# A change to a kernel

A Trainium2 kernel in Tile for eight cores. Each change is traced through the code before it is run; then its result is given, and at the end why.

## The inputs

From the reference program:

~~~python
D_MODEL = 1024
BATCH = 1
SEQ = 1024
DEPTH = 1
GRID_W = 64
CTX_LEN = 256
HEAD_DIM = 64
A_HEADS = 8
A_KV_HEADS = 2
A_GROUPS = A_HEADS // A_KV_HEADS
B_HEADS = 8
B_KV_HEADS = 2
B_GROUPS = B_HEADS // B_KV_HEADS
WINDOW = 128
BLOCK = 128
ROPE_THETA = 10000.0
D_FF = 2816
CONV_WIDTH = 3
LN_EPS = 1e-5
QK_EPS = 1e-6
N_MOD = 6
DEEPNORM_ALPHA = (2.0 * DEPTH) ** 0.25
DEEPNORM_BETA = (8.0 * DEPTH) ** -0.25
OFF_QA = 0
OFF_KA = OFF_QA + A_HEADS * HEAD_DIM
OFF_VA = OFF_KA + A_KV_HEADS * HEAD_DIM
OFF_QB = OFF_VA + A_KV_HEADS * HEAD_DIM
OFF_KB = OFF_QB + B_HEADS * HEAD_DIM
OFF_VB = OFF_KB + B_KV_HEADS * HEAD_DIM
OFF_GA = OFF_VB + B_KV_HEADS * HEAD_DIM
OFF_GB = OFF_GA + D_MODEL
IN_COLS = OFF_GB + D_MODEL
kernel_name = "hybrid_window_axial_gqa_convffn_dit_layer"
_drawn_inputs = setup_float32
def setup_float32(seed: int = 0) -> dict:
    key = jax.random.key(0)
    ks = jax.random.split(key, 24)
    f32 = jnp.float32
    def normal(k, shape, scale):
        return jax.random.normal(k, shape, f32) * scale
    L = DEPTH
    return {
        "x": normal(ks[0], (BATCH, SEQ, D_MODEL), 1.0),
        "c": normal(ks[1], (BATCH, D_MODEL), 1.0),
        "ctx": normal(ks[2], (BATCH, CTX_LEN, D_MODEL), 1.0),
        "c_ctx": normal(ks[3], (D_MODEL,), 1.0),
        "w_mod": normal(ks[4], (L, D_MODEL, N_MOD * D_MODEL), 0.5 * D_MODEL ** -0.5),
        "b_mod": normal(ks[5], (L, N_MOD * D_MODEL), 0.02),
        "w_in": normal(ks[6], (L, D_MODEL, IN_COLS), D_MODEL ** -0.5),
        "b_in": normal(ks[7], (L, IN_COLS), 0.02),
        "attn_sink": normal(ks[8], (L, A_HEADS), 0.5),
        "q_norm_g": 1.0 + normal(ks[9], (L, HEAD_DIM), 0.05),
        "k_norm_g": 1.0 + normal(ks[10], (L, HEAD_DIM), 0.05),
        "w_branch_a": normal(ks[11], (L, A_HEADS * HEAD_DIM, D_MODEL), (A_HEADS * HEAD_DIM) ** -0.5),
        "w_branch_b": normal(ks[12], (L, B_HEADS * HEAD_DIM, D_MODEL), (B_HEADS * HEAD_DIM) ** -0.5),
        "w_out": normal(ks[13], (L, D_MODEL, D_MODEL), DEEPNORM_BETA * D_MODEL ** -0.5),
        "ln1_g": 1.0 + normal(ks[14], (L, D_MODEL), 0.05),
        "ln1_b": normal(ks[15], (L, D_MODEL), 0.02),
        "w_up": normal(ks[16], (L, D_MODEL, 2 * D_FF), D_MODEL ** -0.5),
        "conv_w": normal(ks[17], (L, CONV_WIDTH, 2 * D_FF), CONV_WIDTH ** -0.5),
        "conv_b": normal(ks[18], (L, 2 * D_FF), 0.02),
        "w_down": normal(ks[19], (L, D_FF, D_MODEL), DEEPNORM_BETA * D_FF ** -0.5),
        "ln2_g": 1.0 + normal(ks[20], (L, D_MODEL), 0.05),
        "ln2_b": normal(ks[21], (L, D_MODEL), 0.02),
    }
def setup_float32(seed=0):
    import zlib
    import numpy as np
    out = dict(_drawn_inputs(seed))
    spreads = {}
    factors = {'ctx': 8.0,
     'c_ctx': 4.175,
     'b_mod': 6.204,
     'b_in': 8.0,
     'attn_sink': 8.0,
     'q_norm_g': 8.0,
     'k_norm_g': 8.0,
     'w_branch_a': 3.036,
     'ln1_b': 2.857,
     'conv_b': 8.0,
     'ln2_b': 2.756}
    for name, (base, spread) in spreads.items():
        noise = np.random.default_rng([zlib.crc32(name.encode()), seed]).standard_normal(out[name].shape)
        drawn = base * np.exp(spread * noise) if base else spread * noise
        out[name] = jnp.asarray(drawn.astype(out[name].dtype))
    for name, factor in factors.items():
        out[name] = (out[name] * factor).astype(out[name].dtype)
    return out
def setup_inputs():
    return {k: jnp.asarray(v).astype(jnp.bfloat16) for k, v in setup_float32(0).items()}
~~~

## The kernel

This version passes the check below. Parts that the changes do not touch are left out, as marked.

~~~python
from contextlib import ExitStack
import ml_dtypes
import numpy as np
import concourse.bass as bass
import concourse.tile as tile
from concourse import mybir
from concourse.libnrt import PhysicalAddress, get_dma_mask_from_physical, logical_to_physical_core_id
F32 = mybir.dt.float32
F16 = mybir.dt.float16
BF16 = mybir.dt.bfloat16
ACT = mybir.ActivationFunctionType
ALU = mybir.AluOpType
AX = mybir.AxisListType
NC = 8
P = 128
D = 1024
KT = 8
FF = 2816
NFF = FF // P
CX = 32
NT = P + CX
ALPHA = 2.0 ** 0.25
LN_EPS = 1e-5
QK_EPS = 1e-6
NEG = -1.0e30
VO, CK, CV, SLOT = 256, 386, 450, 482
WIN = 386
DEPTH = 4
ALLCORES = ("core_a", "core_b", "hbm")
def input_shard_spec():
    return {
        "x": (None, ALLCORES, None),
        "ctx": (None, ALLCORES, None),
        "c": (None, ALLCORES),
        "c_ctx": (ALLCORES,),
        "w_mod": (None, ALLCORES, None),
    }
def _tables():
# ... lines 39 to 42 left out
    cos = np.cos(ang).astype(np.float16).reshape(P, NC, P).transpose(1, 0, 2)
# ... lines 44 to 50 left out
    rope = np.concatenate([cos, sin, sel.reshape(NC, P, 2 * NC)], axis=2)
# ... lines 52 to 57 left out
        pm = prev if c > 0 else full
# ... lines 59 to 68 left out
    cst = np.concatenate([eye, -eye, rot, blk], axis=1).astype(np.float16)
    return rope.reshape(NC * P, -1), masks.reshape(NC * P, 4 * P), cst
def kernel(tc, ins, outs):
    nc = tc.nc
    pid = nc.partition_id()
    with tc.manual_schedule():
        _layer(tc, ins, outs[0], pid)
def _layer(tc, ins, out, pid):
# ... lines 77 to 79 left out
    rope_d = nc.inline_tensor(rope_np, name="rope_tab")
    mask_d = nc.inline_tensor(mask_np, name="mask_tab")
    cst_d = nc.inline_tensor(cst_np, name="cst_tab")
    x, ctx = ins["x"][0], ins["ctx"][0]
    w_mod, w_in = ins["w_mod"][0], ins["w_in"][0]
    w_up, w_down = ins["w_up"][0], ins["w_down"][0]
    def kp(ap):
        return ap.rearrange("(k p) c -> p k c", p=P)
    with ExitStack() as es:
        cp = es.enter_context(tc.sbuf_pool(name="cp", bufs=1))
        wp = es.enter_context(tc.sbuf_pool(name="wp", bufs=1))
        up = es.enter_context(tc.sbuf_pool(name="up", bufs=4))
        ap_ = es.enter_context(tc.sbuf_pool(name="ap", bufs=1))
        tp = es.enter_context(tc.sbuf_pool(name="tp", bufs=2))
        ps = es.enter_context(tc.psum_pool(name="ps", bufs=3))
        def st(shape=(P, 512), dt=F32):
            return ps.tile(list(shape), dt, name="st")
        def ob(shape=(P, 512), dt=F32):
            return ps.tile(list(shape), dt, name="ob", bufs=2)
        def mb_(shape=(P, 512), dt=F32):
            return ps.tile(list(shape), dt, name="mb")
        def order(inst, earlier, sync=False):
            for e_ in earlier:
                cls = mybir.DependencyClass.Sync if sync else mybir.DependencyClass.NoSync
                tc.add_manual_dep(inst.ins, e_.ins.name,
                                  mybir.DependencyInfo(cls, mybir.DependencyReason.DATA), reason="issue order")
            return inst
        SP, AQ = nc.sync, nc.scalar
        bulk = []
        def load(dst, src):
            i_ = SP.dma_start(out=dst, in_=src)
            if len(bulk) >= DEPTH:
                order(i_, [bulk[-DEPTH]], sync=True)
            bulk.append(i_)
            return i_
        class Gather:
            def __init__(self, *dsts):
                self.dsts, self.n = dsts, 0
                self.cm = tc.collective(replica_groups=groups, shared_outs=list(dsts), sems=len(dsts))
                self.cc = self.cm.__enter__()
            def send(self, dst, src):
                sem = self.cc.sems[self.n]
                inc = self.cc.remote_dma_broadcast_einops(dst, src, remote_sem=sem, repeat="R p f -> S p R f")
                self.cc.wait_inc(sem, inc, acquire=[self.dsts[self.n]])
                self.n += 1
                if self.n == len(self.dsts):
                    self.cm.__exit__(None, None, None)
        mall = cp.tile([P, NC, 32], F32, name="mall")
        ga = Gather(mall[:])
        cc2 = cp.tile([P, 2], BF16, name="cc2")
        AQ.dma_start(out=cc2[:, 0:1], in_=ins["c"].rearrange("o p -> p o"))
        AQ.dma_start(out=cc2[:, 1:2], in_=ins["c_ctx"].rearrange("(p o) -> p o", o=1))
        wm1 = up.tile([P, 2048], BF16, name="wup")
        for h in range(2):
            load(wm1[:, h * 1024:(h + 1) * 1024], w_mod[:, h * 1024:(h + 1) * 1024])
        cst = cp.tile([P, 4 * P], F16, name="cst")
        AQ.dma_start(out=cst[:], in_=cst_d[:, :])
        i16, ni16, rotm = cst[:, 0:P], cst[:, P:2 * P], cst[:, 2 * P:3 * P]
        rowsb = cp.tile([48, P], BF16, name="rowsb")
        AQ.dma_start(out=rowsb[:], in_=ins["b_mod"][0].rearrange("(k p) -> k p", p=P))
        xn = ap_.tile([P, D], BF16, name="xn")
        load(xn[:], x[:, :])
        cn = ap_.tile([CX, D], BF16, name="cn")
        load(cn[:], ctx[:, :])
        rows2 = cp.tile([54, P], BF16, name="rows2")
        b_in = ins["b_in"]
        SP.dma_start(out=rows2[0:28, :], in_=b_in[0].rearrange("(k p) -> k p", p=P))
        for r0, n_ in ((44, "q_norm_g"), (45, "k_norm_g")):
            SP.dma_start(out=rows2[r0:r0 + 1, :].rearrange("o (j d) -> o j d", j=2),
                         in_=ins[n_][:, :].unsqueeze(1).broadcast_to([1, 2, 64]))
        wkv = up.tile([P, KT, 2, 256], BF16, name="wup")
        wa = wp.tile([P, KT, 2, 512], BF16, name="wA")
        load(wkv[:, :, 1, :], kp(w_in)[:, :, 1280:1536])
        load(wkv[:, :, 0, :], kp(w_in)[:, :, 512:768])
        rope = cp.tile([P, 2 * P + 16], F16, name="rope")
        SP.dma_start(out=rope[:], in_=rope_d[bass.ds(pid * P, P), :])
        vb = cp.tile([P, 2, P], BF16, name="vb")
        SP.dma_start(out=vb[:, 0, :], in_=b_in[:, 640:768].broadcast_to([P, P]))
        SP.dma_start(out=vb[:, 1, :], in_=b_in[:, 1408:1536].broadcast_to([P, P]))
        for br, c0 in ((0, 768), (1, 0)):
            for h in range(2):
                load(wa[:, h * 4:(h + 1) * 4, br, :], kp(w_in)[:, h * 4:(h + 1) * 4, c0:c0 + 512])
        wg = wp.tile([P, KT, 2048], BF16, name="wB")
        def load_gate(h):
            return load(wg[:, :, h * 256:(h + 1) * 256], kp(w_in)[:, :, 1536 + h * 256:1792 + h * 256])
        ksrc = [ap_.tile([P, SLOT], F16, name="ksrc%d" % br) for br in range(2)]
        kall2 = ap_.tile([P, 2, NC, SLOT], F16, name="kall")
        kall = [kall2[:, br] for br in range(2)]
        vctx = ap_.tile([P, 2, 4, 65], F16, name="vctx")
        qall = ap_.tile([P, 2, 2, 4, P], F16, name="qall")
        mz = ap_.tile([P, 16, 65], F16, name="mz")
        vs = []
        for br in range(2):
            nc.vector.memset(ksrc[br][:], 0.0)
            for b_, n_ in ((0, P), (CK, CX)):
                nc.vector.memset(ksrc[br][64:65, b_:b_ + n_], 1.0)
                nc.vector.memset(ksrc[br][0:1, b_ + n_:b_ + 2 * n_], 1.0)
            vs.append(ksrc[br][:, VO:CK].rearrange("p (h c) -> p h c", c=65))
            nc.vector.memset(vs[br][:, :, 64:65], 1.0)
        nc.vector.memset(qall[:], 0.0)
        nc.vector.memset(mz[:], 0.0)
        epsq = cp.tile([P, 1], F32, name="epsq")
        nc.vector.memset(epsq[:], QK_EPS)
        epsz = cp.tile([P, 1], F32, name="epsz")
        nc.vector.memset(epsz[:], LN_EPS / ALPHA ** 2)
        epsl = cp.tile([P, 1], F32, name="epsl")
        nc.vector.memset(epsl[:], LN_EPS)
        onD = cp.tile([P, P], BF16, name="onD")
# ... lines 188 to 190 left out
        ib = cp.tile([P, P], BF16, name="ib")
        nc.gpsimd.tensor_copy(ib[:], i16)
        def warm(n, tile_, rhs):
            for _ in range(n):
                nc.tensor.matmul(tile_, onD[:], rhs, start=True, stop=True)
        nc.scalar.preload_act_table_set("natural_log_exp_and_others")
        th = cp.tile([P, 2], F32, name="th")
        nc.scalar.activation(th[:], cc2[:], ACT.Exp, scale=-1.0)
        AQ.dma_start(out=rows2[28:36, :], in_=ins["ln1_g"][0].rearrange("(k p) -> k p", p=P))
        AQ.dma_start(out=rows2[36:44, :], in_=ins["ln1_b"][0].rearrange("(k p) -> k p", p=P))
        for r0, c0 in ((46, 768), (50, 0)):
            AQ.dma_start(out=rows2[r0:r0 + 4, :].rearrange("j (g d) -> j g d", g=2),
                         in_=b_in[0, c0:c0 + 512].rearrange("(g j d) -> j g d", g=2, j=4))
        nc.vector.tensor_scalar(th[:], th[:], 1.0, None, ALU.add)
        nc.vector.reciprocal(th[:], th[:])
        sc = cp.tile([P, 2], F16, name="sc")
        nc.vector.tensor_tensor(sc[:], th[:], cc2[:], ALU.mult)
        pm = ob((P, 16, 2))
        for t in range(16):
            nc.tensor.matmul(pm[:, t, :], wm1[:, t * P:(t + 1) * P], sc[:], start=True, stop=True)
        msend = cp.tile([P, 32], F32, name="msend")
        nc.vector.tensor_copy(msend[:], pm[:].rearrange("p t c -> p (t c)"))
        ga.send(mall[:], msend[:])
        ga = Gather(kall[0], kall[1])
        xT = ap_.tile([P, KT, NT], F16, name="xT")
        tx = mb_((P, KT * P), BF16)
        for k in range(KT):
            nc.tensor.transpose(tx[:, k * P:(k + 1) * P], xn[:, k * P:(k + 1) * P], ib[:])
        nc.scalar.copy(xT[:, :, 0:P], tx[:].rearrange("p (k t) -> p k t", k=KT))
        tcx = mb_((P, KT * CX), BF16)
        for k in range(KT):
            nc.tensor.transpose(tcx[:, k * CX:(k + 1) * CX], cn[:, k * P:(k + 1) * P], ib[0:CX, 0:CX])
        nc.vector.tensor_copy(xT[:, :, P:NT], tcx[:].rearrange("p (k t) -> p k t", k=KT))
        tb = st((P, 48), BF16)
        nc.tensor.transpose(tb[:], rowsb[:], ib[0:48, 0:48])
        bmod = cp.tile([P, 48], F32, name="bmod")
        nc.vector.tensor_copy(bmod[:], tb[:])
        for b0 in (8, 32):
            nc.vector.tensor_scalar(bmod[:, b0:b0 + 8], bmod[:, b0:b0 + 8], 1.0, None, ALU.add)
        warm(5, st()[:], mz[:].rearrange("p a b -> p (a b)")[:, 0:512])
        t5 = st((P, 54), BF16)
        nc.tensor.transpose(t5[:], rows2[:], ib[0:54, 0:54])
        mod1 = cp.tile([P, 16, 2], F32, name="mod1")
        nc.vector.tensor_reduce(mod1[:].rearrange("p t c -> p (t c)"), mall[:].rearrange("p r f -> p f r"), AX.X, ALU.add)
        nc.vector.tensor_tensor(mod1[:], mod1[:], bmod[:, 0:16].unsqueeze(2).broadcast_to([P, 16, 2]), ALU.add)
        hT = ap_.tile([P, KT, NT], F16, name="hT")
        hct = tp.tile([P, KT, CX], F32, name="varp", bufs=1)
        nc.gpsimd.tensor_tensor(hct[:], xT[:, :, P:NT], mod1[:, 8:16, 1:2].broadcast_to([P, KT, CX]), ALU.mult)
        nc.gpsimd.tensor_tensor(hT[:, :, P:NT], hct[:], mod1[:, 0:8, 1:2].broadcast_to([P, KT, CX]), ALU.add)
        for k in range(KT):
# ... lines 241 to 248 left out
        vec = cp.tile([P, 54], F32, name="vec")
        nc.vector.tensor_copy(vec[:], t5[:])
        bin_, l1g, l1b = vec[:, 0:28], vec[:, 28:36], vec[:, 36:44]
        bq = vec[:, 46:54].rearrange("p (b j) -> p b j", b=2)
        cos, sin = rope[:, 0:P], rope[:, P:2 * P]
        cosg = cp.tile([P, 2, P], F16, name="cosg")
        rotg = cp.tile([P, 2, P], F16, name="rotg")
        def gains(j):
            nc.vector.tensor_scalar(rotg[:, j, :], rotm, vec[:, 44 + j:45 + j], None, ALU.mult)
            nc.vector.tensor_scalar(cosg[:, j, :], cos, vec[:, 44 + j:45 + j], None, ALU.mult)
# ... lines 259 to 261 left out
        kt = tp.tile([P, 2, NT], F16, name="kt", bufs=1)
        sqk = tp.tile([P, NT], BF16, name="sqq", bufs=1)
        vk = tp.tile([P, NT], F32, name="varp", bufs=1)
        rk = tp.tile([P, NT], F16, name="rstd", bufs=1)
        ka, kb = tp.tile([P, 2, P], F16, name="ra"), tp.tile([P, 2, P], F16, name="rb")
        halves = ((0, slice(0, 64)), (1, slice(64, P)))
        def k_mm(br):
            for k in range(KT):
                nc.tensor.matmul(pk[br][:, 0:P], wkv[:, k, 1 - br, 0:P], hx[:, k, :], start=(k == 0), stop=(k == KT - 1))
            for k in range(KT):
                nc.tensor.matmul(pk[br][:, P:NT], wkv[:, k, 1 - br, 0:P], hc[:, k, :], start=(k == 0), stop=(k == KT - 1))
        def vc_mm(br):
            for k in range(KT):
                nc.tensor.matmul(pvc[:, br, :], wkv[:, k, 1 - br, P:256], hc[:, k, :], start=(k == 0), stop=(k == KT - 1))
        def v_out(br):
            nc.vector.tensor_tensor(vs[br][:, :, 0:64], pv[:, (1 - br) * P:(2 - br) * P].rearrange("p (h c) -> p h c", c=64),
                                    vb[:, 1 - br, :].rearrange("p (h c) -> p h c", c=64), ALU.add)
            b_ = 11 if br == 0 else 5
            nc.scalar.activation(ksrc[br][:, CV:CV + CX], pvc[:, br, :], ACT.Identity, bias=bin_[:, b_:b_ + 1])
# ... lines 281 to 290 left out
        for br in range(2):
            vc_mm(br)
        k_mm(1)
        nc.vector.tensor_tensor(ka[:, 0, :], kt[:, 0, 0:P], cosg[:, 1, :], ALU.mult)
        nc.vector.tensor_tensor(kb[:, 0, :], rpb[:], sin, ALU.mult)
        nc.vector.tensor_tensor(ka[:, 0, :], ka[:, 0, :], kb[:, 0, :], ALU.add)
        v_out(0)
        for g, s in halves:
            nc.vector.tensor_tensor(ksrc[0][s, g * P:(g + 1) * P], ka[s, 0, :], rk[s, 0:P], ALU.mult)
            klast = nc.vector.scalar_tensor_tensor(ksrc[0][s, CK + g * CX:CK + (g + 1) * CX], kt[s, 0, P:NT],
                                                   vec[s, 45:46], rk[s, P:NT], ALU.mult, ALU.mult)
        ga.send(kall[0], ksrc[0][:])
        nc.vector.tensor_scalar(kt[:, 1, :], pk[1][:], bin_[:, 4:5], None, ALU.add)
        nc.tensor.matmul(rpa[:], rotm, kt[:, 1, 0:P], start=True, stop=True)
        nc.vector.tensor_tensor(ka[:, 1, :], kt[:, 1, 0:P], cos, ALU.mult)
        for g, s in halves:
            nc.scalar.copy(ksrc[1][s, CK + g * CX:CK + (g + 1) * CX], kt[s, 1, P:NT])
        v_out(1)
        nc.vector.tensor_tensor(kb[:, 1, :], rpa[:], sin, ALU.mult)
        for g, s in halves:
            nc.vector.tensor_tensor(ksrc[1][s, g * P:(g + 1) * P], ka[s, 1, :], kb[s, 1, :], ALU.add)
        ga.send(kall[1], ksrc[1][:])
        order(load_gate(4), [klast], sync=True)
        for h in (5, 6, 7, 0, 1, 2, 3):
            load_gate(h)
        wm2 = up.tile([P, 4096], BF16, name="wup")
        for h in range(2):
            load(wm2[:, h * 2048:(h + 1) * 2048], w_mod[:, 2048 + h * 2048:4096 + h * 2048])
        mask = cp.tile([P, 4, P], BF16, name="mask")
        SP.dma_start(out=mask[:], in_=mask_d[bass.ds(pid * P, P), :])
        sinkb = cp.tile([P, 8], BF16, name="sinkb")
        SP.dma_start(out=sinkb[:], in_=ins["attn_sink"][:, :].broadcast_to([P, 8]))
        rows3 = cp.tile([P, 2, P], BF16, name="rows3")
        cwr = ins["conv_w"][0].rearrange("t (k p) -> (t k) p", p=P)
        SP.dma_start(out=rows3[0:88, 0, :], in_=cwr[0:88, :])
        SP.dma_start(out=rows3[0:44, 1, :], in_=cwr[88:132, :])
        SP.dma_start(out=rows3[44:88, 1, :], in_=ins["conv_b"][0].rearrange("(k p) -> k p", p=P))
        wba = wp.tile([P, 4, D], BF16, name="wba")
        wbb = wp.tile([P, 4, D], BF16, name="wbb")
        wo = wp.tile([P, KT, D], BF16, name="wo")
        for w_, n_ in ((wbb, "w_branch_b"), (wba, "w_branch_a")):
            for h in range(2):
                load(w_[:, h * 2:h * 2 + 2], kp(ins[n_][0])[:, h * 2:h * 2 + 2])
        for h in range(4):
            load(wo[:, h * 2:h * 2 + 2], kp(ins["w_out"][0])[:, h * 2:h * 2 + 2])
        gains(0)
        hbg = cp.tile([P, 16], F32, name="hbg")
        nc.vector.tensor_scalar(hbg[:], vec[:, 12:28], 0.5, None, ALU.mult)
        f2 = lambda z: z.rearrange("p j t -> p (j t)")
        tg = ap_.tile([P, 16, P], F16, name="tg")
        def gate_mm(dst, m):
            for k in range(KT):
                nc.tensor.matmul(dst, wg[:, k, m * P:(m + 1) * P], hx[:, k, :], start=(k == 0), stop=(k == KT - 1))
        def gate_act(src, m):
            nc.scalar.activation(tg[:, m, :], src, ACT.Tanh, scale=0.5, bias=hbg[:, m:m + 1])
        qts = []
        for br in range(2):
            pq = ob()
            wv = wa[:, :, br, :].rearrange("p k (g j d) -> p k j g d", g=2, j=4)
            for j in range(4):
                for k in range(KT):
                    for g in range(2):
                        nc.tensor.matmul(pq[g * 64:(g + 1) * 64, j * P:(j + 1) * P], wv[:, k, j, g, :], hx[:, k, :],
                                         start=(k == 0), stop=(k == KT - 1))
            qt = tp.tile([P, 512], F16, name="qt")
            for j in range(4):
                nc.scalar.activation(qt[:, j * P:(j + 1) * P], pq[:, j * P:(j + 1) * P], ACT.Identity,
                                     bias=bq[:, br, j:j + 1])
            if br == 0:
                sqq = tp.tile([P, 512], BF16, name="sqq", bufs=1)
                nc.scalar.activation(sqq[:], qt[:], ACT.Square)
            qts.append(qt)
        v3 = lambda z: z.rearrange("p (j t) -> p j t", j=4)
        ssq, rpq = st(), st()
        nc.tensor.matmul(ssq[:], cst[:, 3 * P:4 * P], sqq[:], start=True, stop=True)
        vq = tp.tile([P, 512], F32, name="varp", bufs=1)
        rq = tp.tile([P, 512], F16, name="rstd", bufs=1)
        nc.scalar.activation(vq[:], ssq[:], ACT.Ln, bias=epsq[:])
        rqi = nc.scalar.activation(rq[:], vq[:], ACT.Exp, scale=-0.5)
        nc.scalar.preload_act_table_set("exp_and_others")
        for br in range(2):
            ct, rt = ((cosg[:, 0, :], rotg[:, 0, :]), (cos, rotm))[br]
            if br == 1:
                rpq = st()
            nc.tensor.matmul(rpq[:], rt, qts[br][:], start=True, stop=True)
            a = tp.tile([P, 512], F16, name="ra")
            b = tp.tile([P, 512], F16, name="rb")
            nc.vector.tensor_tensor(v3(a[:]), v3(qts[br][:]), ct.unsqueeze(1).broadcast_to([P, 4, P]), ALU.mult)
            nc.vector.tensor_tensor(v3(b[:]), v3(rpq[:]), sin.unsqueeze(1).broadcast_to([P, 4, P]), ALU.mult)
            if br == 0:
                nc.vector.tensor_tensor(a[:], a[:], b[:], ALU.add)
            for g in range(2):
                s = slice(g * 64, g * 64 + 64)
                if br == 0:
                    nc.vector.tensor_tensor(f2(qa[br][g][s]), a[s, :], rq[s, :], ALU.mult)
                else:
                    nc.vector.tensor_tensor(f2(qa[br][g][s]), a[s, :], b[s, :], ALU.add)
        shp = [P, KT, 2, 256]
        chunks = []
        def load_up(ch, w_):
            for gv in range(2):
                load(w_[:, :, gv, :], kp(w_up)[:, :, gv * FF + ch * 256:gv * FF + (ch + 1) * 256])
            chunks.append(w_)
        load_up(0, up.tile(shp, BF16, name="wup"))
        wu3 = wp.tile([P, 3] + shp[1:], BF16, name="wA")
        for ch in range(1, 4):
            load_up(ch, wu3[:, ch - 1])
        for ch in range(4, 6):
            load_up(ch, up.tile(shp, BF16, name="wup"))
        mall2 = cp.tile([P, NC, 32], F32, name="mall2")
        ga = Gather(mall2[:])
        kwin = ap_.tile([P, 2, WIN], F16, name="kwin")
        for n, off in ((0, 7), (1, 1)):
            nc.gpsimd.dma_start(out=kwin[:, n, :], in_=kall[1][:, bass.ds((pid + off) % 8, 1), 0:WIN])
        kcx = [ap_.tile([P, 3, 2 * P], F16, name="kcx%d" % br) for br in range(2)]
        spread = lambda br: (kcx[br][:].rearrange("p c (r t) -> p c r t", t=CX),
                             kall[br][:, :, CK:SLOT].rearrange("p r (c t) -> p c r t", t=CX))
        nc.scalar.copy(*spread(0))
        nc.gpsimd.tensor_copy(*spread(1))
        mx = cp.tile([P, 8, 3], F32, name="mx")
        oT = ap_.tile([P, 8, P], F16, name="oT")
        on = ap_.tile([P, 2, 8, 64], F16, name="on")
        den = cp.tile([P, 2, 8], F32, name="den")
        sink = cp.tile([P, 8], F32, name="sink")
        sk8 = cp.tile([P, 8], F32, name="sk8")
        def rows(br, g):
            pr = ob((P, 4, P))
            row = 64 if g == 0 else 0
            for j in range(4):
                nc.tensor.matmul(pr[0:65, j, :], mz[:, br * 8 + g * 4 + j, :], ni16, start=True, stop=True)
            nc.scalar.copy(qa[br][g][row:row + 1], pr[row:row + 1])
        def max_b(g):
            q_ = qa[0][g]
            hs = slice(g * 4, g * 4 + 4)
            for j in range(4):
                for h in range(2):
                    pt = mb_()
                    nc.tensor.matmul(pt[:], q_[:, j, :], kall[0][:, h * 4:(h + 1) * 4, g * P:(g + 1) * P], start=True, stop=True)
                    nc.vector.tensor_reduce(mx[:, g * 4 + j, h:h + 1], pt[:], AX.X, ALU.max)
                    yield
            for jj in range(2):
                pt = mb_((P, 2, 256))
                for j in range(2):
                    nc.tensor.matmul(pt[:, j, :], q_[:, jj * 2 + j, :], kcx[0][:, g, :], start=True, stop=True)
                nc.vector.tensor_reduce(mx[:, g * 4 + jj * 2:g * 4 + jj * 2 + 2, 2], pt[:], AX.X, ALU.max)
                yield
            nc.vector.tensor_reduce(mz[:, hs, 64 if g == 0 else 0], mx[:, hs, :], AX.X, ALU.max)
        def max_a(g):
            q_ = qa[1][g]
            hs = slice(g * 4, g * 4 + 4)
            for j in range(4):
                pt = mb_((P, 320))
                win = pt[:, 0:256].rearrange("p (n t) -> p n t", n=2)
                nc.tensor.matmul(win, q_[:, j, :], kwin[:, :, g * P:(g + 1) * P], start=True, stop=False)
                nc.tensor.matmul(win, ib[:], mask[:, 0:2, :], start=False, stop=True)
                nc.tensor.matmul(pt[:, 256:320], q_[:, j, :], kcx[1][:, g, 0:64], start=True, stop=True)
                nc.vector.tensor_reduce(mx[:, g * 4 + j, 0:1], pt[:], AX.X, ALU.max)
                yield
                pt = mb_((P, 320))
                nc.tensor.matmul(pt[:, 0:P], q_[:, j, :], ksrc[1][:, g * P:(g + 1) * P], start=True, stop=True)
                nc.tensor.matmul(pt[:, P:320], q_[:, j, :], kcx[1][:, g, 64:256], start=True, stop=True)
                nc.vector.tensor_reduce(mx[:, g * 4 + j, 1:2], pt[:], AX.X, ALU.max)
                yield
            nc.vector.tensor_copy(mx[:, hs, 2], sk8[:, hs])
            nc.vector.tensor_reduce(mz[:, 8 + g * 4:12 + g * 4, 64 if g == 0 else 0], mx[:, hs, :], AX.X, ALU.max)
        def attend(br, g):
            q_ = qa[br][g].rearrange("p j t -> p (j t)")
            vcol = slice(VO + g * 65, VO + g * 65 + 65)
            tiles = []
            if br == 0:
                for r_ in range(NC):
                    tiles.append((kall[0][:, r_, g * P:(g + 1) * P], kall[0][:, r_, vcol], None))
            else:
                tiles.append((ksrc[1][:, g * P:(g + 1) * P], vs[1][:, g, :], None))
            for t in range(2):
                tiles.append((kcx[br][:, g, t * P:(t + 1) * P], vctx[:, t, (1 - br) * 2 + g, :], None))
            if br == 1:
                for n in range(2):
                    tiles.append((kwin[:, n, g * P:(g + 1) * P], kwin[:, n, vcol], n))
            po = ob((P, 4, 65))
            nt = len(tiles)
            pts = []
            def pvmm(i):
                for j in range(4):
                    nc.tensor.matmul(po[:, j, :], pts[i][:, j * P:(j + 1) * P], tiles[i][1],
                                     start=(i == 0 and j == 0), stop=(i == nt - 1), skip_group_check=True)
            for i, (k_, v_, n) in enumerate(tiles):
                s_ = st()
                nc.tensor.matmul(s_[:], k_, q_, start=True, stop=(n is None))
                if n is not None:
                    nc.tensor.matmul(s_[:].rearrange("p (j t) -> p j t", j=4), ib[:],
                                     mask[:, 2 + n, :].unsqueeze(1).broadcast_to([P, 4, P]), start=False, stop=True)
                pt = tp.tile([P, 512], F16, name="pt", bufs=4)
                nc.scalar.activation(pt[:], s_[:], ACT.Exp, scale=0.125)
                pts.append(pt)
                if i > 1:
                    pvmm(i - 2)
                yield
            pvmm(nt - 2)
            pvmm(nt - 1)
            hs = slice(g * 4, g * 4 + 4)
            dn = den[:, br, hs]
            if br == 1:
                es_ = tp.tile([P, 4], F32, name="es")
                mcol = mz[:, 8 + g * 4:12 + g * 4, 64 if g == 0 else 0]
                nc.vector.scalar_tensor_tensor(es_[:], mcol, -0.125, sink[:, hs], ALU.mult, ALU.add)
                nc.scalar.activation(es_[:], es_[:], ACT.Exp)
                nc.vector.tensor_tensor(dn, po[:, :, 64], es_[:], ALU.add)
                nc.vector.reciprocal(dn, dn)
            else:
                nc.vector.reciprocal(dn, po[:, :, 64])
            nc.vector.tensor_tensor(on[:, br, hs, :], po[:, :, 0:64], dn.unsqueeze(2).broadcast_to([P, 4, 64]), ALU.mult)
            yield
        def gates(m0, n_):
            for m in range(m0, m0 + n_):
                pg = mb_((P, P))
                for k in range(KT):
                    nc.tensor.matmul(pg[:], wg[:, k, m * P:(m + 1) * P], hx[:, k, :], start=(k == 0), stop=(k == KT - 1))
                nc.scalar.activation(tg[:, m, :], pg[:], ACT.Tanh, scale=0.5, bias=hbg[:, m:m + 1])
                yield
        def run(g_, n_=1000):
            for _ in range(n_):
                if next(g_, g_) is g_:
                    break
        def one(f, *args):
            f(*args)
            yield
        def vctx_out(br):
            tv = mb_((P, 2, P), F16)
            for t in range(2):
                nc.tensor.transpose(tv[:, t, :], kcx[br][:, 2, t * P:(t + 1) * P], i16)
            nc.scalar.copy(vctx[:, :, (1 - br) * 2:(2 - br) * 2, 0:64], tv[:].rearrange("p t (h d) -> p t h d", h=2))
        gb_, ga_ = gates(8, 8), gates(0, 8)
        m0, m1, m2, m3 = max_b(0), max_b(1), max_a(0), max_a(1)
        a0, a1, a2, a3 = attend(0, 0), attend(0, 1), attend(1, 0), attend(1, 1)
        run(m0, 3)
        for _ in range(4):
            run(m0, 2)
            run(gb_, 1)
        run(m0)
        rows(0, 0)
        vctx_out(0)
        run(m1, 3)
        for i in range(10):
            run(a0, 1)
            run(m1, 1)
            if i == 7:
                run(gb_, 1)
            if i == 8:
                rows(0, 1)
        nc.vector.tensor_copy(sink[:], sinkb[:])
        nc.vector.tensor_scalar(sk8[:], sink[:], 8.0, None, ALU.mult)
        run(a0)
        vctx_out(1)
        run(m2, 2)
        for i in range(10):
            run(a1, 1)
            if i < 6:
                run(m2, 1)
            elif i == 8:
                run(m2)
                rows(1, 0)
            else:
                run(gb_, 1)
        run(m2)
        run(m3, 1)
        run(a1)
        run(m3, 2)
        pm2 = ob((P, 32))
        for t in range(32):
            nc.tensor.matmul(pm2[:, t:t + 1], wm2[:, t * P:(t + 1) * P], sc[:, 0:1], start=True, stop=True)
        msend2 = cp.tile([P, 32], F32, name="msend2")
        nc.vector.tensor_copy(msend2[:], pm2[:])
        ga.send(mall2[:], msend2[:])
        eall = cp.tile([P, NC, KT, 2], F16, name="eall")
        ga = Gather(eall[:])
        mg = ap_.tile([P, KT, P], F16, name="kwin2")
        ma = ap_.tile([P, KT, P], F16, name="xn")
        fl = lambda z: z.rearrange("p k t -> p (k t)")
        def branch(br):
            w_, g0 = ((wbb, 8), (wba, 0))[br]
            to = mb_((P, 512), F16)
            for j in range(4):
                nc.tensor.transpose(to[:, j * P:(j + 1) * P], on[:, br, 2 * j:2 * j + 2, :].rearrange("p h d -> p (h d)"), i16)
            nc.scalar.copy(oT[:, br * 4:br * 4 + 4, :].rearrange("p j t -> p (j t)"), to[:])
            yield
            dst = ma if br == 0 else mg
            for h in range(4):
                pbr = mb_((P, 2, P))
                for m in (2 * h, 2 * h + 1):
                    for j in range(4):
                        nc.tensor.matmul(pbr[:, m % 2, :], w_[:, j, m * P:(m + 1) * P], oT[:, br * 4 + j, :],
                                         start=(j == 0), stop=(j == 3))
                ks = slice(2 * h, 2 * h + 2)
                nc.vector.scalar_tensor_tensor(dst[:, ks, :], tg[:, g0 + 2 * h:g0 + 2 * h + 2, :], 1.0, pbr[:],
                                               ALU.add, ALU.mult)
                if br == 1:
                    nc.vector.tensor_tensor(mg[:, ks, :], mg[:, ks, :], ma[:, ks, :], ALU.add)
                yield
        for i in range(5):
            run(a2, 1)
            run(m3, 1)
        run(m3)
        run(gb_)
        run(a2)
        run(ga_, 1)
        rows(1, 1)
        run(ga_, 2)
        br0 = branch(0)
        for i in range(5):
            run(a3, 1)
            run(ga_, 1)
        run(a3)
        run(ga_)
        nc.scalar.preload_act_table_set("natural_log_exp_and_others")
        run(br0)
        load_up(6, up.tile(shp, BF16, name="wup"))
        wu4 = wp.tile([P, 4] + shp[1:], BF16, name="wB")
        for ch in range(7, 11):
            load_up(ch, wu4[:, ch - 7])
        for _ in branch(1):
            pass
        mod2 = cp.tile([P, 32], F32, name="mod2")
        nc.vector.tensor_reduce(mod2[:], mall2[:].rearrange("p r f -> p f r"), AX.X, ALU.add)
        nc.vector.tensor_tensor(mod2[:], mod2[:], bmod[:, 16:48], ALU.add)
        gate1, shift2, scale2, gate2 = (mod2[:, i_ * 8:(i_ + 1) * 8] for i_ in range(4))
        g1h = cp.tile([P, KT], F32, name="g1h")
        nc.vector.tensor_scalar(g1h[:], gate1, 0.5 / ALPHA, None, ALU.mult)
        g2x = ap_.tile([P, KT, P], F16, name="cn")
        nc.gpsimd.tensor_copy(g2x[:], gate2.unsqueeze(2).broadcast_to([P, KT, P]))
        z = ap_.tile([P, KT, P], F16, name="z")
        sqz = ap_.tile([P, KT, P], BF16, name="on")
        pstat = st((P, 2, P))
        def stats(m):
            nc.tensor.matmul(pstat[:, 0, :], onD[:], z[:, m, :], start=(m == 0), stop=False, skip_group_check=True)
            nc.tensor.matmul(pstat[:, 1, :], onD[:], sqz[:, m, :], start=False, stop=(m == KT - 1), skip_group_check=True)
        for m in range(KT):
            py = mb_((P, P))
            for k in range(KT):
                nc.tensor.matmul(py[:], wo[:, k, m * P:(m + 1) * P], mg[:, k, :], start=(k == 0), stop=(k == KT - 1))
            nc.vector.scalar_tensor_tensor(z[:, m, :], py[:], g1h[:, m:m + 1], xT[:, m, 0:P], ALU.mult, ALU.add)
            nc.scalar.activation(sqz[:, m, :], z[:, m, :], ACT.Square)
            if m > 2:
                stats(m - 3)
        gs2 = cp.tile([P, KT], F32, name="gs2")
        nc.vector.tensor_tensor(gs2[:], scale2, l1g, ALU.mult)
        bs2 = cp.tile([P, KT], F32, name="bs2")
        nc.vector.tensor_tensor(bs2[:], scale2, l1b, ALU.mult)
        nc.vector.tensor_tensor(bs2[:], bs2[:], shift2, ALU.add)
        for m in range(KT - 3, KT):
            stats(m)
        warm(12, ob()[:], oT[:, 0:4, :].rearrange("p j t -> p (j t)"))
        mean16 = ap_.tile([P, P], F16, name="mean16")
        nc.vector.tensor_copy(mean16[:], pstat[:, 0, :])
        msq = ap_.tile([P, P], F32, name="msq")
        nc.scalar.activation(msq[:], pstat[:, 0, :], ACT.Square)
        var = ap_.tile([P, P], F32, name="var")
        nc.vector.tensor_tensor(var[:], pstat[:, 1, :], msq[:], ALU.subtract)
        nc.scalar.activation(var[:], var[:], ACT.Ln, bias=epsz[:])
        rst = ap_.tile([P, P], F16, name="rst")
        nc.scalar.activation(rst[:], var[:], ACT.Exp, scale=-0.5)
        h2 = ap_.tile([P, KT, 130], F16, name="h2")
        esend = cp.tile([P, KT, 2], F16, name="esend")
        ze = cp.tile([P, KT, 2], F32, name="ze")
# ... lines 655 to 673 left out
        x1 = ap_.tile([P, KT, P], F16, name="hT")
        ag = cp.tile([P, 2, KT], F32, name="ag")
# ... lines 676 to 680 left out
        for k0, n_, nm in ((0, 4, "wbb"), (4, 4, "wba"), (8, 8, "wo")):
            w_ = wp.tile([P, n_, D], BF16, name=nm)
# ... lines 683 to 685 left out
        gb2 = ap_.tile([P, 2, D], BF16, name="gb2")
        load(gb2[:, 0, :], ins["ln2_g"][:, :].broadcast_to([P, D]))
        load(gb2[:, 1, :], ins["ln2_b"][:, :].broadcast_to([P, D]))
        cvw = cp.tile([P, 2, 88], F32, name="cvw")
# ... lines 690 to 694 left out
        actT = ap_.tile([P, NFF, P], F16, name="kall")
        n_up = [0]
        def bank(shape, dt=F32):
            n_up[0] += 1
            return (mb_, st, ob, mb_, st, mb_, st, ob)[n_up[0] % 8](shape, dt)
        def up_mm(m, pu, cols, hcols):
            w_ = chunks[m // 2]
            cs = slice((m % 2) * P, (m % 2) * P + P)
            for gv in range(2):
                for i, k in enumerate((0, 4, 1, 5, 6, 2, 7, 3)):
                    nc.tensor.matmul(pu[:, gv, cols], w_[:, k, gv, cs], h2[:, k, hcols], start=(i == 0), stop=(i == KT - 1))
        pend = []
        def conv(m, pu):
            tt = []
            for gv in range(2):
                c_ = gv * NFF + m
                t_ = tp.tile([P, P], F32, name=("cva", "cvb")[gv], bufs=3)
# ... lines 712 to 719 left out
        def finish():
            m, tt = pend.pop(0)
            sg = tp.tile([P, P], F32, name="sg")
            nc.scalar.activation(sg[:], tt[0][:], ACT.Silu)
            nc.gpsimd.tensor_tensor(actT[:, m, :], sg[:], tt[1][:], ALU.mult)
        EARLY = 4
        held = []
# ... lines 727 to 730 left out
        hal = cp.tile([P, 2, KT, NC], F16, name="hal")
# ... lines 732 to 744 left out
        x1n = ap_.tile([P, D], F16, name="xn")
        g2b = ap_.tile([P, D], F16, name="mz")
        for m in range(EARLY, NFF):
# ... lines 748 to 763 left out
            if m == 15:
                for k0, n_ in ((16, 4), (20, 2)):
                    w_ = up.tile([P, n_, D], BF16, name="wup")
# ... lines 767 to 771 left out
        fall = wp.tile([P, NC, D], BF16, name="wA")
        z2 = ap_.tile([P, D], F16, name="tg")
        cuts = (0, 512, 896, 1024)
        stt = cp.tile([P, 3, 6], F32, name="stt")
# ... lines 776 to 783 left out
        mv = cp.tile([P, 2], F32, name="mv")
        nc.vector.bn_aggr(mv[:], stt[:].rearrange("p a b -> p (a b)"))
        r2 = cp.tile([P, 1], F32, name="r2")
        nc.scalar.activation(r2[:], mv[:, 1:2], ACT.Ln, bias=epsl[:])
        nc.scalar.activation(r2[:], r2[:], ACT.Exp, scale=-0.5)
        fin = ap_.tile([P, D], BF16, name="oT")
        n2 = ap_.tile([P, D], F16, name="z")
        nmr = cp.tile([P, 1], F32, name="nmr")
# ... lines 792 to 821 left out
~~~

## The check

Each version is built for the chip and then run in the instruction-level simulator with its race detector on. The run must end, and the outputs must be finite and agree with the reference within bounds. A version can fail by a data race, a semaphore race, a deadlock, NaN or inf, wrong values, a read of memory that it has not written, or a refusal by the build. The simulator fills memory that was never written with NaN and refuses most reads of bytes that still belong to an earlier tile. Tile gives a tile its slot at its first write; tiles of one tag take their slots in the order in which the code first writes them, while other ready work may be reordered; a deadlock over slots is found when the kernel is built.

## Change 1, to the kernel above

~~~diff
--- before.py
+++ after.py
@@ -104,7 +104,7 @@
                 tc.add_manual_dep(inst.ins, e_.ins.name,
                                   mybir.DependencyInfo(cls, mybir.DependencyReason.DATA), reason="issue order")
             return inst
-        SP, AQ = nc.sync, nc.scalar
+        SP, AQ, GQ = nc.sync, nc.scalar, nc.gpsimd
         bulk = []
         def load(dst, src):
             i_ = SP.dma_start(out=dst, in_=src)
@@ -143,22 +143,18 @@
         load(cn[:], ctx[:, :])
         rows2 = cp.tile([54, P], BF16, name="rows2")
         b_in = ins["b_in"]
-        SP.dma_start(out=rows2[0:28, :], in_=b_in[0].rearrange("(k p) -> k p", p=P))
+        GQ.dma_start(out=rows2[0:28, :], in_=b_in[0].rearrange("(k p) -> k p", p=P))
         for r0, n_ in ((44, "q_norm_g"), (45, "k_norm_g")):
-            SP.dma_start(out=rows2[r0:r0 + 1, :].rearrange("o (j d) -> o j d", j=2),
+            GQ.dma_start(out=rows2[r0:r0 + 1, :].rearrange("o (j d) -> o j d", j=2),
                          in_=ins[n_][:, :].unsqueeze(1).broadcast_to([1, 2, 64]))
+        GQ.dma_start(out=rows2[28:36, :], in_=ins["ln1_g"][0].rearrange("(k p) -> k p", p=P))
+        GQ.dma_start(out=rows2[36:44, :], in_=ins["ln1_b"][0].rearrange("(k p) -> k p", p=P))
+        for r0, c0 in ((46, 768), (50, 0)):
+            GQ.dma_start(out=rows2[r0:r0 + 4, :].rearrange("j (g d) -> j g d", g=2),
+                         in_=b_in[0, c0:c0 + 512].rearrange("(g j d) -> j g d", g=2, j=4))
         wkv = up.tile([P, KT, 2, 256], BF16, name="wup")
         wa = wp.tile([P, KT, 2, 512], BF16, name="wA")
         load(wkv[:, :, 1, :], kp(w_in)[:, :, 1280:1536])
-        load(wkv[:, :, 0, :], kp(w_in)[:, :, 512:768])
-        rope = cp.tile([P, 2 * P + 16], F16, name="rope")
-        SP.dma_start(out=rope[:], in_=rope_d[bass.ds(pid * P, P), :])
-        vb = cp.tile([P, 2, P], BF16, name="vb")
-        SP.dma_start(out=vb[:, 0, :], in_=b_in[:, 640:768].broadcast_to([P, P]))
-        SP.dma_start(out=vb[:, 1, :], in_=b_in[:, 1408:1536].broadcast_to([P, P]))
-        for br, c0 in ((0, 768), (1, 0)):
-            for h in range(2):
-                load(wa[:, h * 4:(h + 1) * 4, br, :], kp(w_in)[:, h * 4:(h + 1) * 4, c0:c0 + 512])
         wg = wp.tile([P, KT, 2048], BF16, name="wB")
         def load_gate(h):
             return load(wg[:, :, h * 256:(h + 1) * 256], kp(w_in)[:, :, 1536 + h * 256:1792 + h * 256])
@@ -196,11 +192,6 @@
         nc.scalar.preload_act_table_set("natural_log_exp_and_others")
         th = cp.tile([P, 2], F32, name="th")
         nc.scalar.activation(th[:], cc2[:], ACT.Exp, scale=-1.0)
-        AQ.dma_start(out=rows2[28:36, :], in_=ins["ln1_g"][0].rearrange("(k p) -> k p", p=P))
-        AQ.dma_start(out=rows2[36:44, :], in_=ins["ln1_b"][0].rearrange("(k p) -> k p", p=P))
-        for r0, c0 in ((46, 768), (50, 0)):
-            AQ.dma_start(out=rows2[r0:r0 + 4, :].rearrange("j (g d) -> j g d", g=2),
-                         in_=b_in[0, c0:c0 + 512].rearrange("(g j d) -> j g d", g=2, j=4))
         nc.vector.tensor_scalar(th[:], th[:], 1.0, None, ALU.add)
         nc.vector.reciprocal(th[:], th[:])
         sc = cp.tile([P, 2], F16, name="sc")
@@ -209,9 +200,17 @@
         for t in range(16):
             nc.tensor.matmul(pm[:, t, :], wm1[:, t * P:(t + 1) * P], sc[:], start=True, stop=True)
         msend = cp.tile([P, 32], F32, name="msend")
-        nc.vector.tensor_copy(msend[:], pm[:].rearrange("p t c -> p (t c)"))
+        mlast = nc.vector.tensor_copy(msend[:], pm[:].rearrange("p t c -> p (t c)"))
         ga.send(mall[:], msend[:])
         ga = Gather(kall[0], kall[1])
+        order(load(wkv[:, :, 0, :], kp(w_in)[:, :, 512:768]), [mlast], sync=True)
+        rope = cp.tile([P, 2 * P + 16], F16, name="rope")
+        SP.dma_start(out=rope[:], in_=rope_d[bass.ds(pid * P, P), :])
+        vb = cp.tile([P, 2, P], BF16, name="vb")
+        SP.dma_start(out=vb[:, 0, :], in_=b_in[:, 640:768].broadcast_to([P, P]))
+        SP.dma_start(out=vb[:, 1, :], in_=b_in[:, 1408:1536].broadcast_to([P, P]))
+        for h in range(2):
+            load(wa[:, h * 4:(h + 1) * 4, 0, :], kp(w_in)[:, h * 4:(h + 1) * 4, 768:1280])
         xT = ap_.tile([P, KT, NT], F16, name="xT")
         tx = mb_((P, KT * P), BF16)
         for k in range(KT):
@@ -310,8 +309,11 @@
         for g, s in halves:
             nc.vector.tensor_tensor(ksrc[1][s, g * P:(g + 1) * P], ka[s, 1, :], kb[s, 1, :], ALU.add)
         ga.send(kall[1], ksrc[1][:])
-        order(load_gate(4), [klast], sync=True)
-        for h in (5, 6, 7, 0, 1, 2, 3):
+        for h in range(2):
+            qld = load(wa[:, h * 4:(h + 1) * 4, 1, :], kp(w_in)[:, h * 4:(h + 1) * 4, 0:512])
+            if h == 0:
+                order(qld, [klast], sync=True)
+        for h in (4, 5, 6, 7, 0, 1, 2, 3):
             load_gate(h)
         wm2 = up.tile([P, 4096], BF16, name="wup")
         for h in range(2):
@@ -343,8 +345,8 @@
                 nc.tensor.matmul(dst, wg[:, k, m * P:(m + 1) * P], hx[:, k, :], start=(k == 0), stop=(k == KT - 1))
         def gate_act(src, m):
             nc.scalar.activation(tg[:, m, :], src, ACT.Tanh, scale=0.5, bias=hbg[:, m:m + 1])
-        qts = []
-        for br in range(2):
+        v3 = lambda z: z.rearrange("p (j t) -> p j t", j=4)
+        def q_proj(br):
             pq = ob()
             wv = wa[:, :, br, :].rearrange("p k (g j d) -> p k j g d", g=2, j=4)
             for j in range(4):
@@ -352,30 +354,31 @@
                     for g in range(2):
                         nc.tensor.matmul(pq[g * 64:(g + 1) * 64, j * P:(j + 1) * P], wv[:, k, j, g, :], hx[:, k, :],
                                          start=(k == 0), stop=(k == KT - 1))
+                if j % 2:
+                    yield
             qt = tp.tile([P, 512], F16, name="qt")
             for j in range(4):
-                nc.scalar.activation(qt[:, j * P:(j + 1) * P], pq[:, j * P:(j + 1) * P], ACT.Identity,
-                                     bias=bq[:, br, j:j + 1])
+                js = slice(j * P, (j + 1) * P)
+                if br == 0 and j % 2:
+                    nc.vector.tensor_scalar(qt[:, js], pq[:, js], bq[:, br, j:j + 1], None, ALU.add)
+                else:
+                    nc.scalar.activation(qt[:, js], pq[:, js], ACT.Identity, bias=bq[:, br, j:j + 1])
+            ct, rt = ((cosg[:, 0, :], rotg[:, 0, :]), (cos, rotm))[br]
+            rpq = st()
+            nc.tensor.matmul(rpq[:], rt, qt[:], start=True, stop=True)
             if br == 0:
                 sqq = tp.tile([P, 512], BF16, name="sqq", bufs=1)
                 nc.scalar.activation(sqq[:], qt[:], ACT.Square)
-            qts.append(qt)
-        v3 = lambda z: z.rearrange("p (j t) -> p j t", j=4)
-        ssq, rpq = st(), st()
-        nc.tensor.matmul(ssq[:], cst[:, 3 * P:4 * P], sqq[:], start=True, stop=True)
-        vq = tp.tile([P, 512], F32, name="varp", bufs=1)
-        rq = tp.tile([P, 512], F16, name="rstd", bufs=1)
-        nc.scalar.activation(vq[:], ssq[:], ACT.Ln, bias=epsq[:])
-        rqi = nc.scalar.activation(rq[:], vq[:], ACT.Exp, scale=-0.5)
-        nc.scalar.preload_act_table_set("exp_and_others")
-        for br in range(2):
-            ct, rt = ((cosg[:, 0, :], rotg[:, 0, :]), (cos, rotm))[br]
-            if br == 1:
-                rpq = st()
-            nc.tensor.matmul(rpq[:], rt, qts[br][:], start=True, stop=True)
+                ssq = st()
+                nc.tensor.matmul(ssq[:], cst[:, 3 * P:4 * P], sqq[:], start=True, stop=True)
+                vq = tp.tile([P, 512], F32, name="varp", bufs=1)
+                rq = tp.tile([P, 512], F16, name="rstd", bufs=1)
+                nc.scalar.activation(vq[:], ssq[:], ACT.Ln, bias=epsq[:])
+                nc.scalar.activation(rq[:], vq[:], ACT.Exp, scale=-0.5)
+                nc.scalar.preload_act_table_set("exp_and_others")
             a = tp.tile([P, 512], F16, name="ra")
             b = tp.tile([P, 512], F16, name="rb")
-            nc.vector.tensor_tensor(v3(a[:]), v3(qts[br][:]), ct.unsqueeze(1).broadcast_to([P, 4, P]), ALU.mult)
+            nc.vector.tensor_tensor(v3(a[:]), v3(qt[:]), ct.unsqueeze(1).broadcast_to([P, 4, P]), ALU.mult)
             nc.vector.tensor_tensor(v3(b[:]), v3(rpq[:]), sin.unsqueeze(1).broadcast_to([P, 4, P]), ALU.mult)
             if br == 0:
                 nc.vector.tensor_tensor(a[:], a[:], b[:], ALU.add)
@@ -385,27 +388,18 @@
                     nc.vector.tensor_tensor(f2(qa[br][g][s]), a[s, :], rq[s, :], ALU.mult)
                 else:
                     nc.vector.tensor_tensor(f2(qa[br][g][s]), a[s, :], b[s, :], ALU.add)
-        shp = [P, KT, 2, 256]
-        chunks = []
-        def load_up(ch, w_):
-            for gv in range(2):
-                load(w_[:, :, gv, :], kp(w_up)[:, :, gv * FF + ch * 256:gv * FF + (ch + 1) * 256])
-            chunks.append(w_)
-        load_up(0, up.tile(shp, BF16, name="wup"))
-        wu3 = wp.tile([P, 3] + shp[1:], BF16, name="wA")
-        for ch in range(1, 4):
-            load_up(ch, wu3[:, ch - 1])
-        for ch in range(4, 6):
-            load_up(ch, up.tile(shp, BF16, name="wup"))
-        mall2 = cp.tile([P, NC, 32], F32, name="mall2")
-        ga = Gather(mall2[:])
+            yield
+        for _ in q_proj(0):
+            pass
         kwin = ap_.tile([P, 2, WIN], F16, name="kwin")
-        for n, off in ((0, 7), (1, 1)):
-            nc.gpsimd.dma_start(out=kwin[:, n, :], in_=kall[1][:, bass.ds((pid + off) % 8, 1), 0:WIN])
         kcx = [ap_.tile([P, 3, 2 * P], F16, name="kcx%d" % br) for br in range(2)]
         spread = lambda br: (kcx[br][:].rearrange("p c (r t) -> p c r t", t=CX),
                              kall[br][:, :, CK:SLOT].rearrange("p r (c t) -> p c r t", t=CX))
-        nc.scalar.copy(*spread(0))
+        nc.gpsimd.tensor_copy(*spread(0))
+        mall2 = cp.tile([P, NC, 32], F32, name="mall2")
+        ga = Gather(mall2[:])
+        for n, off in ((0, 7), (1, 1)):
+            nc.gpsimd.dma_start(out=kwin[:, n, :], in_=kall[1][:, bass.ds((pid + off) % 8, 1), 0:WIN])
         nc.gpsimd.tensor_copy(*spread(1))
         mx = cp.tile([P, 8, 3], F32, name="mx")
         oT = ap_.tile([P, 8, P], F16, name="oT")
@@ -523,31 +517,44 @@
         gb_, ga_ = gates(8, 8), gates(0, 8)
         m0, m1, m2, m3 = max_b(0), max_b(1), max_a(0), max_a(1)
         a0, a1, a2, a3 = attend(0, 0), attend(0, 1), attend(1, 0), attend(1, 1)
-        run(m0, 3)
-        for _ in range(4):
-            run(m0, 2)
-            run(gb_, 1)
         run(m0)
         rows(0, 0)
         vctx_out(0)
         run(m1, 3)
+        qA = q_proj(1)
         for i in range(10):
             run(a0, 1)
             run(m1, 1)
-            if i == 7:
-                run(gb_, 1)
+            if i in (3, 5, 7):
+                run(qA, 1)
             if i == 8:
                 rows(0, 1)
         nc.vector.tensor_copy(sink[:], sinkb[:])
         nc.vector.tensor_scalar(sk8[:], sink[:], 8.0, None, ALU.mult)
         run(a0)
         vctx_out(1)
-        run(m2, 2)
+        shp = [P, KT, 2, 256]
+        chunks = []
+        def load_up(ch, w_):
+            for gv in range(2):
+                load(w_[:, :, gv, :], kp(w_up)[:, :, gv * FF + ch * 256:gv * FF + (ch + 1) * 256])
+            chunks.append(w_)
+        load_up(0, up.tile(shp, BF16, name="wup"))
+        wu3 = wp.tile([P, 3] + shp[1:], BF16, name="wA")
+        for ch in range(1, 4):
+            load_up(ch, wu3[:, ch - 1])
+        for ch in range(4, 6):
+            load_up(ch, up.tile(shp, BF16, name="wup"))
+        run(m2, 1)
+        run(gb_, 1)
+        run(m2, 1)
         for i in range(10):
             run(a1, 1)
             if i < 6:
                 run(m2, 1)
-            elif i == 8:
+                if i % 2:
+                    run(gb_, 1)
+            elif i == 7:
                 run(m2)
                 rows(1, 0)
             else:
@@ -599,17 +606,21 @@
         br0 = branch(0)
         for i in range(5):
             run(a3, 1)
-            run(ga_, 1)
+            if i < 3:
+                run(ga_, 1)
+            if i == 3:
+                run(br0, 1)
         run(a3)
+        run(br0)
+        br1 = branch(1)
+        run(br1, 1)
         run(ga_)
-        nc.scalar.preload_act_table_set("natural_log_exp_and_others")
-        run(br0)
         load_up(6, up.tile(shp, BF16, name="wup"))
         wu4 = wp.tile([P, 4] + shp[1:], BF16, name="wB")
         for ch in range(7, 11):
             load_up(ch, wu4[:, ch - 7])
-        for _ in branch(1):
-            pass
+        run(br1)
+        nc.scalar.preload_act_table_set("natural_log_exp_and_others")
         mod2 = cp.tile([P, 32], F32, name="mod2")
         nc.vector.tensor_reduce(mod2[:], mall2[:].rearrange("p r f -> p f r"), AX.X, ALU.add)
         nc.vector.tensor_tensor(mod2[:], mod2[:], bmod[:, 16:48], ALU.add)
@@ -624,10 +635,20 @@
         def stats(m):
             nc.tensor.matmul(pstat[:, 0, :], onD[:], z[:, m, :], start=(m == 0), stop=False, skip_group_check=True)
             nc.tensor.matmul(pstat[:, 1, :], onD[:], sqz[:, m, :], start=False, stop=(m == KT - 1), skip_group_check=True)
+        pys = [mb_((P, P)), mb_((P, P))]
+        def wo_mm(py, m, k):
+            nc.tensor.matmul(py[:], wo[:, k, m * P:(m + 1) * P], mg[:, k, :], start=(k == 0), stop=(k == KT - 1))
+        for k0 in range(0, KT, 4):
+            for m in range(2):
+                for k in range(k0, k0 + 4):
+                    wo_mm(pys[m], m, k)
         for m in range(KT):
-            py = mb_((P, P))
-            for k in range(KT):
-                nc.tensor.matmul(py[:], wo[:, k, m * P:(m + 1) * P], mg[:, k, :], start=(k == 0), stop=(k == KT - 1))
+            if m > 1:
+                py = mb_((P, P))
+                for k in range(KT):
+                    wo_mm(py, m, k)
+            else:
+                py = pys[m]
             nc.vector.scalar_tensor_tensor(z[:, m, :], py[:], g1h[:, m:m + 1], xT[:, m, 0:P], ALU.mult, ALU.add)
             nc.scalar.activation(sqz[:, m, :], z[:, m, :], ACT.Square)
             if m > 2:
~~~

### Trace

1. The hunks, in order.
   - `GQ = nc.gpsimd` is added. All writers of `rows2` move to that queue.
   - The `wkv[:, :, 0, :]`, `rope`, `vb` and `wa` br 0 loads move below `ga.send(mall[:], ...)`. The first of them gets a Sync edge from `mlast`.
   - The `wa` br 1 loads move after `ga.send(kall[1], ...)`, behind `klast`. `load_gate(4)` follows them.
   - The Q projection becomes the generator `q_proj`, touching tags `ob`, `st`, `qt`, `sqq`, `varp`, `rstd`, `ra` and `rb`. `q_proj(1)` runs inside the `a0` loop.
   - `spread(0)` moves from ScalarE to gpsimd, ahead of `Gather(mall2[:])`. The `load_up` block for chunks 0 to 5 (tags `wup`, `wA`) moves after `run(a0)`.
   - The gate, branch and table-preload order changes.
   - The first two `wo` outputs use `pys`, two `mb` banks.

2. `rows2`: is every row written before `nc.tensor.transpose(t5[:], rows2[:], ...)`? The rows are 0:28, 28:36, 36:44, 44, 45, 46:50 and 50:54, which is all 54. Source and destination are both BF16, so nothing casts, and each DMA ends in SBUF. They carry no transpose, which the Trainium skill ties to SP/ACT queues. They stand in the code before the gpsimd copy into `ib` and need no earlier result, so the queue does not stall behind them. The read of `rows2` is tracked by tile.

3. Can the `mlast` edge close a cycle on SP? SP holds wm1 (two loads), xn, cn and wkv half 1, then the held wkv half 0. `mlast` copies `pm`, which needs `wm1[:, t * P:(t + 1) * P]` and `sc`. `sc` comes from `cc2`, which arrives on AQ. All of these precede the held load. The ring in `load` puts wkv half 1 behind wm1 half 0, wkv half 0 behind wm1 half 1, and the two `wa` loads behind xn and cn. Every edge points backward.

4. `klast` edge: the two `wa` br 1 loads are held by `klast`, which needs `kt`, `rk` and `vec`. Those come from `wkv` and `rows2`, and none from `wa` br 1 or a gate. `rope` and `vb` are written before `gains`, `cos` and `v_out` use them. The columns also agree: br 0 takes 768:1280 and br 1 takes 0:512, as the removed loop had it.

5. `q_proj(0)` is drained on the spot. `rpq = st()` is written first, then `ssq = st()`: two of three `st` slots. `varp` passes from `vk` to `vq` and `rstd` from `rk` to `rq`; the readers of the old tiles, `klast` among them, stand earlier. The new `nc.vector.tensor_scalar(qt[:, js], pq[:, js], bq[...], None, ALU.add)` has one PSUM tensor input and an F32 `[P, 1]` scalar, which is legal. ScalarE and VectorE now read one `pq` bank. The Trainium skill calls simultaneous access of that kind a collision; Tile serializes two engines on one bank within a tensor, so it closes.

6. `q_proj(1)`: the call at i=3 runs j=0 and 1, i=5 runs j=2 and 3, and i=7 runs the remainder through the last yield. `rq` is bound only under `br == 0` and read only under `br == 0`. In `pq`, a start for column block j clears has_written bits of finished blocks only; by the Trainium skill's account of first_mm their data stays. `po` lies in another bank, so its open accumulation is untouched. `qa[1]` is complete at i=7, before `run(m2, 1)` and `rows(1, 0)`.

7. `ob` has two slots. The first writes run: pq(0), pr(0,0), po(a0) at i=2, pq(1) at i=3, pr(0,1) at i=8, po(a1). At i=8 does pr find a slot? po(a0) is still open until `run(a0)`. pq(1) was last read by the four bias instructions at i=7, so its slot is releasable by instructions already ahead. An allocator taking from the free pool gives pr that slot. A strict rotation would hand it po's slot and block, since `nc.scalar.copy(qa[br][g][row:row + 1], pr[...])` precedes a0's end. Slots are described as coming from a free pool, so the first reading holds; it remains the finest margin here.

8. Later `ob` demand: `rows(1, 0)` at i=7 has po(a1) and pr, two tiles. `pm2` follows `run(a1)`. po(a2), pr(1,1) and po(a3) follow with at most two alive. In the `a0` loop `st` adds only `rpq` for br 1, consumed by the VectorE multiply in the same step.

9. Slots of `wA` and `wup`: `wu3` is first written after `run(a0)`, while the last matmul on `wa` is emitted at i=5. `wup` goes wm1, wkv, wm2, chunk 0 in four slots; chunks 4 and 5 follow finished readers of wm1 and wkv. Chunk 6 needs wm2's readers, which precede it through `pm2`. SP waiting on these holds back no load needed by attention.

10. `spread(0)` on gpsimd is SBUF to SBUF with the same shape and dtype as `spread(1)`. It reads `kall[0]`, acquired in `send`, and stands before `Gather(mall2[:])`. The previous `Gather` exits inside its second `send`, so no collective is nested. `kcx[0]` is written before the tail of `max_b` and `vctx_out(0)` in code order. The kwin DMAs sit between gathers as tracked reads.

11. Gates: `gb_` advances 1, then 3 at odd i<6, then i=6, 8, 9, for 7 of 8; `run(gb_)` finishes it before `br0` reads tg 8:16. `ga_` advances 1+2+3=6 and `run(ga_)` ends it before `run(br1)` multiplies by tg 0:8. `br1`'s first step transposes `on[:, 1]` after `run(a3)`. `wu4` replaces `wg` after the last gate matmul.
   - `max_a` has 8 yields: 2 before the loop, 6 within, and `run(m2)` at i=7 writes `mz` before `rows(1, 0)`.

12. `pys`: two of three `mb` banks, each a separate bank, so interleaved groups keep their bits: m=0 k 0..3, m=1 k 0..3, then k 4..7 of each. start falls at k=0 and stop at k=7. m=2 takes the third bank and m=3 waits on the read of `pys[0]`. The natural-log preload now follows every Tanh and Exp of attention, before the Ln on `var`. `rqi` and `qts` vanish; no printed line reads them.

13. Weighing: no printed access loses its writer and no edge points forward. The riskiest new access is the `ob` slot of `rows(0, 1)` at i=8, closed by the pq(1) reads finished in program order at i=7. A clean run is forecast, with a slot deadlock as the residual risk.

Verdict before the run: it passes the check (chance of passing: 77 in 100).

### Result

The version passed the check.

## Why change 1 passed

A near version deadlocked:

~~~text
concourse.bass_interp.DeadlockException: Deadlock detected!
Tile ob_721 (needed by I-722, InstMatmult from kernel.py::414) is waiting for a slot of tag 'ob' (without tag= or offset=, a tile's tag is its name) of pool 'ps' (bufs=2); all of that tag's slots are held by ob_567, ob_615.
Tile wup_1303 (needed by I-1304, InstDMACopy from kernel.py::110) is waiting for a slot of tag 'wup' (without tag= or offset=, a tile's tag is its name) of pool 'up' (bufs=4); all of that tag's slots are held by wup_384, wup_764, wup_774, wup_777.
If the tiles on a line above must be live at the same time, raise bufs= for their tag or give some of them another tag.
[cut]
~~~

From that version to this one:

~~~diff
--- before.py
+++ after.py
@@ -526,9 +526,8 @@
             run(a0, 1)
             run(m1, 1)
-            if i in (4, 6):
+            if i in (3, 5, 7):
                 run(qA, 1)
             if i == 8:
                 rows(0, 1)
-        run(qA)
         nc.vector.tensor_copy(sink[:], sinkb[:])
         nc.vector.tensor_scalar(sk8[:], sink[:], 8.0, None, ALU.mult)
~~~

The tightest place is tag `ob`, two PSUM slots, inside the `a0` loop. `po` of `attend(0, 0)` is first written at i=2 and read only in `run(a0)`, after the loop. `pq` of `q_proj(1)` is first written at i=3. At i=8 `rows(0, 1)` needs a slot for `pr`. `if i in (3, 5, 7):` makes the third resume fall at i=7, which emits the four ScalarE bias reads, the last readers of `pq`. `pr` can then take that slot while `po` stays open.

The near version resumed at i=4 and 6 only. Its second resume stopped at the yield after j=3, before any read of `pq`; those reads came with `run(qA)` after the loop, behind `rows(0, 1)`. Its message says tile `ob_721`, needed by an `InstMatmult`, waits while `ob_567` and `ob_615` hold both slots. Counting the tiles and instructions that the code creates from one number to the next makes these `pr` of `rows(0, 1)`, `po` and `pq`. The matmuls that finish `po` stand behind the blocked one on TensorE.

The `wup_1303` line is likely a consequence: chunk 6 waits for `wm2`, whose `pm2` matmuls also stand behind it.

The deciding rules are Tile's: by the check's description a slot is taken at the first write, in code order; a tile holds its slot until all accesses to it are done; and under this kernel's `tc.manual_schedule()` each engine issues its instructions in the order written.

On a chip. No chip run of this version is shown, and a pass in the simulator leaves that open.

The trace in hindsight. The forecast was right. Step 7 decided it: it counts `po` and `pq` as the two `ob` holders at i=8 and closes on the reads at i=7, the point that separates this version from the near one. Step 10 is false in "The kwin DMAs sit between gathers": they stand after `ga = Gather(mall2[:])` and before its send, inside that open collective. The pass settles step 7's doubt about strict rotation for this build: `pr` did not have to wait for `po`. Step 7 left that to a reading of the allocator. Steps 4 and 5 rested partly on left-out lines, those that first use `pk[0]`, `vk` and `rk`.

To carry over. When a generator holding a PSUM tile is interleaved with other work, list the tag's live tiles at each new first write and check that the last readers of one of them, not merely its last matmul, are emitted before that write.
